# A change to a kernel

A Trainium2 kernel in Tile. Each change is traced through the code before it is run; then its result is given, and at the end why.

## The inputs

From the reference program:

~~~python
D_MODEL = 1024
BATCH = 1
SEQ = 256
DEPTH = 2
N_MIXERS = 2
ATTN_HEADS = 16
ATTN_HEAD_DIM = D_MODEL // ATTN_HEADS
ROT_DIM = ATTN_HEAD_DIM // 4
ROPE_THETA = 500000.0
MOBA_BLOCK = 256
MOBA_TOPK = 3
Q_CHUNK = 64
MLSTM_HEADS = 8
MLSTM_QK_DIM = D_MODEL // (2 * MLSTM_HEADS)
MLSTM_V_DIM = D_MODEL // MLSTM_HEADS
MLSTM_CHUNK = 64
GATE_SOFTCAP = 15.0
MLSTM_IN_WIDTH = 2 * MLSTM_HEADS * MLSTM_QK_DIM + MLSTM_HEADS * MLSTM_V_DIM + D_MODEL + 2 * MLSTM_HEADS
D_FF = ((8 * D_MODEL + 3 * 256 - 1) // (3 * 256)) * 256
RMS_EPS = 1e-6
kernel_name = "hybrid_moba_mlstm_swiglu"
_drawn_inputs = setup_inputs
def setup_inputs(seed: int = 0) -> dict:
    key = jax.random.key(seed)
    ks = jax.random.split(key, 16)
    n_attn = (DEPTH + 1) // 2
    n_mlstm = DEPTH // 2
    out_scale = (2 * DEPTH) ** -0.5
    def dense(k, shape, fan_in, scale=1.0):
        return jax.random.normal(k, shape, jnp.float32) * (scale * fan_in ** -0.5)
    def gain(k, shape):
        return 1.0 + 0.02 * jax.random.normal(k, shape, jnp.float32)
    x = jax.random.normal(ks[0], (BATCH, SEQ, D_MODEL), jnp.float32)
    attn_norm = gain(ks[1], (n_attn, D_MODEL))
    attn_w_qkv = dense(ks[2], (n_attn, D_MODEL, 3 * D_MODEL), D_MODEL)
    attn_w_o = dense(ks[3], (n_attn, D_MODEL, D_MODEL), D_MODEL, out_scale)
    mlstm_norm = gain(ks[4], (n_mlstm, D_MODEL))
    mlstm_w_in = dense(ks[5], (n_mlstm, D_MODEL, MLSTM_IN_WIDTH), D_MODEL)
    i_bias = 0.1 * jax.random.normal(ks[6], (n_mlstm, MLSTM_HEADS), jnp.float32)
    f_bias = (jnp.linspace(3.0, 6.0, MLSTM_HEADS, dtype=jnp.float32)[None, :]
              + 0.1 * jax.random.normal(ks[7], (n_mlstm, MLSTM_HEADS), jnp.float32))
    mlstm_b_gates = jnp.concatenate([i_bias, f_bias], axis=-1)
    mlstm_head_norm = gain(ks[8], (n_mlstm, D_MODEL))
    mlstm_w_out = dense(ks[9], (n_mlstm, D_MODEL, D_MODEL), D_MODEL, out_scale)
    ffn_norm = gain(ks[10], (DEPTH, D_MODEL))
    ffn_w_gate_up = dense(ks[11], (DEPTH, D_MODEL, 2 * D_FF), D_MODEL)
    ffn_w_down = dense(ks[12], (DEPTH, D_FF, D_MODEL), D_FF, out_scale)
    final_norm = gain(ks[13], (D_MODEL,))
    return {"x": x, "attn_norm": attn_norm, "attn_w_qkv": attn_w_qkv, "attn_w_o": attn_w_o,
            "mlstm_norm": mlstm_norm, "mlstm_w_in": mlstm_w_in, "mlstm_b_gates": mlstm_b_gates,
            "mlstm_head_norm": mlstm_head_norm, "mlstm_w_out": mlstm_w_out,
            "ffn_norm": ffn_norm, "ffn_w_gate_up": ffn_w_gate_up, "ffn_w_down": ffn_w_down,
            "final_norm": final_norm}
def setup_inputs(seed=0):
    import zlib
    import numpy as np
    out = dict(_drawn_inputs(seed))
    spreads = {}
    factors = {'attn_norm': 8.0,
     'mlstm_norm': 4.339,
     'mlstm_head_norm': 8.0,
     'ffn_norm': 4.773,
     'final_norm': 2.739}
    for name, (base, spread) in spreads.items():
        noise = np.random.default_rng([zlib.crc32(name.encode()), seed]).standard_normal(out[name].shape)
        drawn = base * np.exp(spread * noise) if base else spread * noise
        out[name] = __import__('jax').numpy.asarray(drawn.astype(out[name].dtype))
    for name, factor in factors.items():
        out[name] = (out[name] * factor).astype(out[name].dtype)
    return out
~~~

## The kernel

This version passes the check below. Parts that the changes do not touch are left out, as marked.

~~~python
# ... lines 1 to 4 stand in the diff
from concourse import mybir
from concourse._compat import with_exitstack
F32 = mybir.dt.float32
F32R = mybir.dt.float32r
BF16 = mybir.dt.bfloat16
AF = mybir.ActivationFunctionType
ALU = mybir.AluOpType
PSUM = bass.MemoryType.PSUM
P = 128
S = 256
NF = 8
# ... lines 16 to 29 stand in the diff
    def outer(name):
        return [(name + "*", k, 0) for k in range(NF)]
    def ffn(l):
        n = outer(f"gu{l}")
        nd = 0
        for j in range(4, NJ):
            while nd <= j - LAG and j >= 6:
                n.append((f"d{l}", nd // 2, nd % 2))
                nd += 1
            n += each(f"gu{l}", [j])
        return n + [(f"d{l}", i // 2, i % 2) for i in range(nd, NJ)]
    n = outer("aqk") + each("av", (0, 1)) + each("aqk", (4, 5, 6)) + each("av", (2,)) + each("aqk", (7,))
    n += each("av", (3,)) + each("ao", range(4)) + ffn(0)
    n += outer("mqk") + each("mv", (0, 1)) + each("mo", (0, 1)) + each("mv", (2, 3)) + each("mo", (2, 3))
# ... lines 44 to 56 stand in the diff
    acc_pool = ctx.enter_context(tc.tile_pool(name="acc", bufs=4, space=PSUM))
    ctx.enter_context(tc.manual_schedule(engines={mybir.EngineType.PE}))
    def ps_tile():
        return ps_pool.tile([P, 512], F32, name="ps", tag="ps")
    def acc_tile():
        return acc_pool.tile([P, 512], F32, name="acc", tag="acc")
    warm = const.tile([P, S], BF16, name="warm")
    nc.gpsimd.memset(warm, 0.0)
    wps = acc_tile()
    for _ in range(WARM):
# ... lines 67 to 89 stand in the diff
        for c in range(len(split), min(upto, len(names))):
# ... lines 91 to 97 stand in the diff
                    n0.feed(c)
            split[c] = (wh, wl)
    def unit(name, i, h, look=LOOK):
        c = index[(name, i, h)]
        prefetch(c + 1 + look)
        return split[c]
# ... lines 104 to 106 left out
    ident = tab_t[:, C_ID:C_ID + P]
    meancol = const.tile([P, 1], F32, name="meancol")
    nc.gpsimd.memset(meancol, 1.0 / 1024.0)
    mhalf = const.tile([P, 2], F32, name="mhalf")
    nc.gpsimd.memset(mhalf, -0.5)
    def mm(o, lhsT, rhs, start, stop):
        nc.tensor.matmul(o, lhsT=lhsT, rhs=rhs, start=start, stop=stop, skip_group_check=True)
    def mm3(o, a, b, start, stop):
        mm(o, a[0], b[0], start, False)
        mm(o, a[0], b[1], False, False)
        mm(o, a[1], b[0], False, stop)
    class Norm:
        def __init__(self, col):
            self.col = col
            self.h = xp.tile([P, NF, S], F32R, name="xh", tag="xh")
            self.l = xp.tile([P, NF, S], F32R, name="xl", tag="xl")
            self.ssum = None
            self.order = ExitStack()
        def feed(self, f):
            wc = vt[:, self.col + f:self.col + f + 1]
            nc.scalar.activation(self.h[:, f], X[:, f], AF.Copy, scale=wc)
            nc.vector.scalar_tensor_tensor(out=self.l[:, f], in0=X[:, f], scalar=wc,
                                           in1=self.h[:, f].bitcast(F32), op0=ALU.mult, op1=ALU.subtract)
        def square(self, f):
            if self.ssum is None:
                self.ssum = sm.tile([P, S], F32, name="ssum", tag="ssum", bufs=1)
                nc.gpsimd.tensor_mul(self.ssum, X[:, f], X[:, f])
            else:
                sq = sm.tile([P, S], F32, name="sq", tag="sq")
                nc.gpsimd.tensor_mul(sq, X[:, f], X[:, f])
                nc.gpsimd.tensor_add(self.ssum, self.ssum, sq)
        def mean(self):
            ms = acc_tile()
# ... lines 140 to 144 left out
        def rows(self):
            pb = acc_tile()
            for t in range(2):
                nc.tensor.transpose(pb[:, t * P:(t + 1) * P], self.r[:, t:t + 1].to_broadcast([P, P]), ident)
            self.R = sm.tile([P, S], F32, name="R", tag="R")
            nc.scalar.copy(self.R, pb[:, 0:S])
        def R2(self):
            return self.R.unsqueeze(1).to_broadcast([P, 2, S])
        def x(self, f):
            return (self.h[:, f], self.l[:, f])
        def xt(self, f, t):
            return (self.h[:, f, t * P:(t + 1) * P], self.l[:, f, t * P:(t + 1) * P])
    def pair_block(name, i, n, bank):
        for k in range(NF):
            if k % 4 == 0:
                u = unit(name, i, k // 4)
            for g in range(2):
                o = (k % 4) * S + g * P
                mm3(bank[:, g * S:(g + 1) * S], (u[0][:, o:o + P], u[1][:, o:o + P]), n.x(k),
                    k == 0 and g == 0, k == NF - 1)
            yield
    def first_block(name, n):
        banks = [ps_tile() for _ in range(4)]
        for k in range(NF):
            u = unit(name + "*", k, 0)
            for i in range(4):
                for g in range(2):
                    o = i * S + g * P
                    mm3(banks[i][:, g * S:(g + 1) * S], (u[0][:, o:o + P], u[1][:, o:o + P]), n.x(k),
# ... lines 174 to 185 stand in the diff
                u = unit(name, i0 + k // 4, k // 2 % 2)
            for t in range(2):
# ... lines 188 to 214 stand in the diff
        for f in fs:
            o = f * P
            mm3(acc[f // 2][:, (f % 2) * S:(f % 2 + 1) * S], (u[0][:, o:o + P], u[1][:, o:o + P]), rhs,
                first and f % 2 == 0, last)
    def out_steps(acc, name, i, src):
        for b in range(4):
            if i == 0:
                acc.append(acc_tile())
            if b == 0:
                u, rhs = unit(name, i // 2, i % 2), src.pop(i)
            out_tiles(acc, u, rhs, i == 0, False, fs=(2 * b, 2 * b + 1))
            yield
    def residual(acc, b):
# ... lines 228 to 293 stand in the diff
    nc.gpsimd.tensor_copy(idb, ident)
    triu = tab_t[:, C_TRIU:C_TRIU + P]
    tris = tab_t[:, C_TRIS:C_TRIS + P]
    sel = const.tile([P, 8], F32R, name="sel")
    nc.gpsimd.tensor_copy(sel, tab_t[:, C_ID2:C_ID2 + 8])
    AR = const.tile([P, 384], F32R, name="AR")
    nc.gpsimd.memset(AR.bitcast(F32), 0.0)
    def stacks(pool, mv, bufs, ubufs=2):
        u = pool.tile([P, 1024], F32R, name="u", tag="u", bufs=ubufs)
        nc.scalar.copy(u[:, 0:512], mv)
        nc.vector.tensor_sub(u[:, 512:1024], mv, u[:, 0:512].bitcast(F32))
        st = pool.tile([P, 2, 768], F32R, name="stk", tag="stk", bufs=bufs)
        for hh in range(2):
            r = slice(hh * 64, hh * 64 + 64)
            nc.sync.dma_start(out=st[0:64, hh].bitcast(F32), in_=u[r, 0:768].bitcast(F32))
            nc.sync.dma_start(out=st[64:128, hh, 0:512].bitcast(F32), in_=u[r, 512:1024].bitcast(F32))
            nc.sync.dma_start(out=st[64:128, hh, 512:768].bitcast(F32), in_=u[r, 0:256].bitcast(F32))
        return st
    def dots(o, T, a0, na, m0, nm):
        a = T[:, 256 + a0:256 + a0 + na]
        mm(o, a, T[:, m0:m0 + nm], True, False)
        mm(o, a, T[:, 512 + m0:512 + m0 + nm], False, True)
    with ExitStack() as actx:
        ap = actx.enter_context(tc.tile_pool(name="attn", bufs=3))
        ap1 = actx.enter_context(tc.tile_pool(name="attn1", bufs=1))
# ... lines 319 to 322 left out
        VT = ap1.tile([P, 2, 16, P], F32R, name="VT")
        swap = [8 + i if i < 8 else i - 8 if i < 16 else i for i in range(32)]
        st = {}
        def rotary(hp, bank):
            b3 = bank.rearrange("p (g t) -> p g t", g=2)
# ... lines 328 to 365 stand in the diff
            pt = pr.pop(h)
# ... lines 367 to 372 stand in the diff
            nc.vector.tensor_sub(pl, tp[:, 0:384], ph.bitcast(F32))
            pT[h] = (ph, pl)
        ot = {}
        pair = {}
        def values(h):
            hp, hh = h // 2, h % 2
            if hh == 0:
                pair[hp] = ps_tile()
            po = pair[hp]
            c = hh * S
            a = pT.pop(h)
            mm(po[:, c:c + S], VT[:, 0, h], a[0][:, 0:S], True, False)
            mm(po[:, c:c + S], VT[:, 0, h], a[1][:, 0:S], False, False)
            mm(po[:, c + P:c + S], VT[:, 1, h], a[0][:, S:384], False, False)
# ... lines 387 to 392 stand in the diff
                nc.scalar.copy(o[r, :], po[q, hh * S:(hh + 1) * S])
                nc.vector.tensor_add(o[r, :], po[r, hh * S:(hh + 1) * S], o[r, :])
            oh = ap.tile([P, S], F32R, name="oh", tag="oh", bufs=4)
            ol = ap.tile([P, S], F32R, name="ol", tag="ol", bufs=4)
            nc.scalar.copy(oh, o)
            nc.vector.tensor_sub(ol, o, oh.bitcast(F32))
            ot[hp] = (oh, ol)
# ... lines 400 to 423 stand in the diff
                                 n.R2())
            s = fp.tile([P, S], F32, name="sil", tag="sil", bufs=2)
            nc.scalar.activation(s, t[:, 0:S], AF.Silu)
            hd = fp.tile([P, S], F32, name="hd", tag="hd", bufs=2)
            nc.vector.tensor_mul(hd, s, t[:, S:512])
            hh = fp.tile([P, S], F32R, name="hh", tag="hh", bufs=7)
            hl = fp.tile([P, S], F32R, name="hl", tag="hl", bufs=7)
            nc.scalar.copy(hh, hd)
            nc.vector.tensor_sub(hl, hd, hh.bitcast(F32))
            hid[j] = (hh, hl)
        banks = first_block(f"gu{l}", n)
        for j in range(4):
# ... lines 436 to 444 stand in the diff
                down(nd)
                nd += 1
            b = ps_tile() if j > 4 else acc_tile()
# ... lines 448 to 458 stand in the diff
        mp = mctx.enter_context(tc.tile_pool(name="ml", bufs=2))
        m1 = mctx.enter_context(tc.tile_pool(name="ml1", bufs=1))
        VV = m1.tile([P, 2, 8, 258], F32R, name="VV")
        nc.gpsimd.memset(VV[:, :, :, 128:129].bitcast(F32), 1.0)
        nc.gpsimd.memset(VV[:, :, :, 257:258].bitcast(F32), 0.0)
        og = m1.tile([P, 2, 1024], F32, name="og")
        nc.scalar.activation(dummy, dummy, AF.Exp)
        banks = first_block("mqk", n)
        mst = {}
        for hp in range(4):
            qkt = m1.tile([P, 512], F32, name=f"mqk{hp}")
            nc.vector.tensor_mul(qkt.rearrange("p (g t) -> p g t", g=2),
                                 banks[hp].rearrange("p (g t) -> p g t", g=2), n.R2())
# ... lines 472 to 480 stand in the diff
                vh = VV[:, t, 4 * i:4 * i + 4, 0:P]
                vl = VV[:, t, 4 * i:4 * i + 4, 129:257]
                nc.scalar.activation(vh, src, AF.Copy, scale=n.r[:, t:t + 1])
                nc.vector.scalar_tensor_tensor(out=vl, in0=src, scalar=n.r[:, t:t + 1], in1=vh.bitcast(F32),
                                               op0=ALU.mult, op1=ALU.subtract)
        G = m1.tile([P, 2, 16], F32, name="G")
        logf = m1.tile([P, 2, 8], F32, name="logf")
        bias = m1.tile([P, 3, 8], F32, name="bias")
        em = m1.tile([P, 2, 8], F32, name="em")
# ... lines 490 to 499 stand in the diff
            e = m1.tile([P, 2, 8], F32, name="ge")
            nc.vector.scalar_tensor_tensor(out=e, in0=gf, scalar=-1.0, in1=gf, op0=ALU.mult, op1=ALU.max)
            nc.scalar.activation(e, e, AF.Exp, scale=-1.0)
            d = m1.tile([P, 2, 8], F32, name="gd")
            z = m1.tile([P, 2, 8], F32, name="gz")
            nc.vector.tensor_scalar(d, e, 2.0, None, op0=ALU.add)
            nc.vector.reciprocal(d, d)
            nc.vector.tensor_mul(z, e, d)
            z2 = m1.tile([P, 2, 8], F32, name="gz2")
            nc.vector.tensor_mul(z2, z, z)
            p = m1.tile([P, 2, 8], F32, name="gpoly")
            nc.gpsimd.tensor_scalar(p, z2, 2.0 / 15.0, 2.0 / 13.0, op0=ALU.mult, op1=ALU.add)
            for c in (11, 9, 7, 5, 3, 1):
                nc.gpsimd.tensor_mul(p, p, z2)
                nc.gpsimd.tensor_scalar(p, p, 2.0 / c, None, op0=ALU.add)
            nc.gpsimd.tensor_mul(p, p, z)
            nc.vector.scalar_tensor_tensor(out=logf, in0=gf, scalar=0.0, in1=p, op0=ALU.min, op1=ALU.subtract)
        zrow = m1.tile([8, S], F32, name="zrow")
        nc.gpsimd.memset(zrow, 0.0)
        mrow = m1.tile([8, S], F32, name="mrow")
        frow = m1.tile([8, S], F32, name="frow")
        def gates_2():
            fp = ps_tile()
            mm(fp[:, 0:16], triu, logf.rearrange("p a b -> p (a b)"), True, True)
# ... lines 524 to 530 left out
            rows = m1.tile([8, 512], F32, name="rows", tag="rows")
            nc.scalar.copy(rows, rp[0:8, :])
            nc.vector.tensor_tensor_scan(mrow, rows[:, 0:S], rows[:, S:512], 0.0, ALU.add, ALU.max)
            for t in range(2):
                sl = slice(t * P, (t + 1) * P)
# ... lines 536 to 541 left out
        def gates_3():
# ... lines 543 to 547 left out
        def heads_e(h):
            ep = ps_tile()
            mm(ep[:, 0:384], sel[:, h:h + 1].to_broadcast([P, P]), AR, True, False)
            mm(ep[:, 0:S], idb, emask, False, True)
            E = mp.tile([P, 384], F32, name="E", tag="E", bufs=2)
            for i, b in enumerate((1, 0, 2)):
                nc.scalar.activation(E[:, i * P:(i + 1) * P], ep[:, i * P:(i + 1) * P], AF.Exp,
                                     bias=bias[:, b, h:h + 1])
            pmat[h] = E
        def heads_a(h):
            E = pmat[h]
            T = mst[h // 2][:, h % 2]
            sp = ps_tile()
            dots(sp[:, P:384], T, 0, P, 0, S)
            dots(sp[:, 0:P], T, P, P, P, P)
            nc.vector.scalar_tensor_tensor(out=E, in0=sp[:, 0:384], scalar=0.125, in1=E, op0=ALU.mult, op1=ALU.mult)
            ph = mp.tile([P, 384], F32R, name="mph", tag="mph", bufs=3)
            pl = mp.tile([P, 384], F32R, name="mpl", tag="mpl", bufs=3)
            nc.scalar.copy(ph, E)
            nc.vector.tensor_sub(pl, E, ph.bitcast(F32))
            pmat[h] = (ph, pl)
        ym = {}
        hpre = {}
        def heads_b(h, t):
            if t == 0:
                hpre[h] = (mp.tile([P, 2, 129], F32, name="hpre", tag="hpre", bufs=2),
                           sm.tile([P, 8], F32, name="hsc", tag="hsc", bufs=3))
            ph, pl = pmat[h]
            hp_, sc = hpre[h]
            sq = mp.tile([P, P], F32, name="hsq", tag="hsq", bufs=1)
            ssq, d2, rs = sc[:, 0:2], sc[:, 2:4], sc[:, 4:6]
            blocks = ((P, 0),) if t == 0 else ((S, 0), (0, 1))
            nb = ps_tile()
            for i, (o, s) in enumerate(blocks):
                mm(nb[:, 0:258], ph[:, o:o + P], VV[:, s, h], i == 0, False)
                mm(nb[:, 0:258], pl[:, o:o + P], VV[:, s, h], False, i == len(blocks) - 1)
            nc.scalar.copy(hp_[:, t], nb[:, 128:257])
            nc.vector.tensor_add(hp_[:, t, 1:129], nb[:, 0:P], hp_[:, t, 1:129])
            nc.scalar.activation(sq, hp_[:, t, 1:129], AF.Square, scale=128.0 ** -0.5, accum_out=ssq[:, t:t + 1])
            if t == 0:
                return
            nc.vector.tensor_mul(d2, hp_[:, :, 0], hp_[:, :, 0])
            nc.vector.tensor_tensor(out=d2, in0=d2, in1=em[:, :, h], op=ALU.max)
            nc.vector.scalar_tensor_tensor(out=rs, in0=d2, scalar=EPS, in1=ssq, op0=ALU.mult, op1=ALU.add)
            nc.gpsimd.tensor_tensor(out=rs, in0=rs, in1=mhalf, op=ALU.pow)
            y = mp.tile([P, 2, P], F32, name="y", tag="y", bufs=3)
            for t in range(2):
                nc.vector.scalar_tensor_tensor(out=y[:, t], in0=hp_[:, t, 1:129], scalar=rs[:, t:t + 1],
                                               in1=og[:, t, h * P:(h + 1) * P], op0=ALU.mult, op1=ALU.mult)
            ym[h] = y
        yt = {}
        def heads_c(h):
            y = ym.pop(h)
            tp = ps_tile()
            for t in range(2):
                nc.tensor.transpose(tp[:, t * P:(t + 1) * P], y[:, t], ident)
            yh = mp.tile([P, S], F32R, name="yh", tag="yh", bufs=5)
            yl = mp.tile([P, S], F32R, name="yl", tag="yl", bufs=5)
            hn = vt[:, V_HEAD + h:V_HEAD + h + 1]
            nc.scalar.activation(yh, tp[:, 0:S], AF.Copy, scale=hn)
            nc.vector.scalar_tensor_tensor(out=yl, in0=tp[:, 0:S], scalar=hn, in1=yh.bitcast(F32), op0=ALU.mult,
                                           op1=ALU.subtract)
            yt[h] = (yh, yl)
        def o_evict(i, banks):
            rh = sm.tile([P, 2], F32, name="rh", tag="rh")
            nc.vector.tensor_scalar(rh, n.r, 0.5, None, op0=ALU.mult)
            for t in range(2):
                o = og[:, t, i * 512:(i + 1) * 512]
# ... lines 616 to 638 stand in the diff
def _tables():
    import numpy as np
    t = np.zeros((P, C_END), np.float32)
    pos = np.arange(S, dtype=np.float32)
    inv = np.float32(500000.0) ** (-np.arange(0, 16, 2, dtype=np.float32) / np.float32(16))
    ang = pos[:, None] * inv.astype(np.float32)[None, :]
    cos, sin = np.cos(ang).T, np.sin(ang).T
# ... lines 646 to 651 left out
    i, j = np.arange(P)[:, None], np.arange(P)[None, :]
    t[:, C_AMASK + P:C_AMASK + S] = np.where(j <= i, 0.0, -1e30)
    t[:, C_ID:C_ID + P] = np.eye(P)
    t[:, C_EMASK:C_EMASK + S] = np.tile(np.where(i <= j, 0.0, -30000.0), (1, 2))
# ... lines 656 to 661 left out
def _chunks(d):
# ... lines 663 to 671 left out
    def rows(a, i, h):
# ... lines 673 to 679 left out
    for n, i, h in unit_names():
        if n.endswith("*"):
            a, ca, cb = pairs[n[:-1]]
            c = np.stack([a[i * P:(i + 1) * P, c0:c0 + 512].reshape(P, 4, P) for c0 in (ca, cb)], axis=2)
            c = c.reshape(P, 1024)
        elif n in pairs:
            a, ca, cb = pairs[n]
            c = pair(a, ca + i * P, cb + i * P, h)
        elif n == "av":
            c = wide(wq, 2048, i, h)
        elif n == "ao":
            c = rows(wo, i, h)
        elif n == "mv":
            c = wide(wi, 1024, i, h)
        elif n == "mo":
            c = wide(wi, 2048, i, h)
        elif n == "mout":
            c = rows(wu, i, h)
        else:
            c = rows(d["ffn_w_down"][int(n[1])], i, h)
        out.append(c)
    return np.stack(out)
def kernel(**inputs):
    import numpy as np
    import concourse.bacc as bacc
    from concourse.bass_utils import run_bass_kernel_spmd
    d = {k: np.asarray(v) for k, v in inputs.items()}
    def col(v):
# ... lines 708 to 729 stand in the diff
~~~

## The check

Each version is built for the chip and then run in the instruction-level simulator with its race detector on. The run must end, and the outputs must be finite and agree with the reference within bounds. A version can fail by a data race, a semaphore race, a deadlock, NaN or inf, wrong values, a read of memory that it has not written, or a refusal by the build. The simulator fills memory that was never written with NaN and refuses most reads of bytes that still belong to an earlier tile. Tile gives a tile its slot at its first write; tiles of one tag take their slots in the order in which the code first writes them, while other ready work may be reordered; a deadlock over slots is found when the kernel is built.

## Change 1, to the kernel above

~~~diff
--- before.py
+++ after.py
@@ -1,4 +1,5 @@
 from contextlib import ExitStack
+from heapq import heappop, heappush
 from itertools import islice
 import concourse.bass as bass
 import concourse.tile as tile
@@ -16,14 +17,18 @@
 NJ = 22
 EPS = 1e-6
 LOOK = 4
+WBUFS = 8
 RAW = 4
 LAG = 5
-WARM = 20
-A_START, A_STEP, A_T, A_V, A_V8 = 24, 3.0, 7, 11, 66
+WARM = 16
+P_POOL = ()
+A_D1, A_D2, A_D3, A_D4, A_D5, A_D6, A_R, A_S = 1, 4, 1, 1, 1, 1, 3, 4
+MAN = {mybir.EngineType.DVE, mybir.EngineType.Activation}
+A_START, A_STEP, A_T, A_V, A_V8 = 26, 3.0, 9, 16, 66
 M_START, M_STEP, M_A, M_B, M_C, M_G2, M_G3 = 32, 5.0, 2, 8, 18, 22, 26
 C_COS, C_SIN, C_AMASK, C_ID = 0, 256, 512, 768
 C_EMASK, C_TRIU, C_TRIS, C_ID2, C_END = 896, 1152, 1280, 1408, 1416
-V_ATTN, V_FFN0, V_MLSTM, V_FFN1, V_FINAL, V_HEAD, V_BIAS, V_END = 0, 8, 16, 24, 32, 40, 48, 64
+V_ATTN, V_FFN0, V_MLSTM, V_FFN1, V_HEAD, V_BIAS, V_END = 0, 8, 16, 24, 32, 40, 56
 def unit_names():
     def each(name, ids):
         return [(name, i, h) for i in ids for h in range(2)]
@@ -44,13 +49,13 @@
     n += each("mout", range(4)) + ffn(1)
     return n
 @with_exitstack
-def trunk_kernel(ctx: ExitStack, tc: tile.TileContext, x, w, wg, vec, tab, out):
+def trunk_kernel(ctx: ExitStack, tc: tile.TileContext, x, w, wg, fw, tab, out):
     nc = tc.nc
     names = unit_names()
     index = {n: i for i, n in enumerate(names)}
     const = ctx.enter_context(tc.tile_pool(name="const", bufs=1))
     raw_pool = ctx.enter_context(tc.tile_pool(name="raw", bufs=RAW))
-    w_pool = ctx.enter_context(tc.tile_pool(name="wsplit", bufs=8))
+    w_pool = ctx.enter_context(tc.tile_pool(name="wsplit", bufs=WBUFS))
     xp = ctx.enter_context(tc.tile_pool(name="xp", bufs=1))
     sm = ctx.enter_context(tc.tile_pool(name="small", bufs=2))
     ps_pool = ctx.enter_context(tc.tile_pool(name="ps", bufs=4, space=PSUM))
@@ -67,23 +72,25 @@
         nc.tensor.matmul(wps[:, 0:S], lhsT=warm[:, 0:P], rhs=warm, start=True, stop=True)
     dummy = const.tile([P, 1], F32, name="dummy")
     nc.scalar.activation(dummy, warm[:, 0:1], AF.Exp)
-    X = xp.tile([P, NF, S], F32, name="X")
-    vt = const.tile([P, V_END], F32, name="vt")
+    XV = xp.tile([P, V_END + NF * S], F32, name="XV")
+    vt = XV[:, 0:V_END]
+    X = XV[:, V_END:].rearrange("p (f t) -> p f t", f=NF)
     tab_t = const.tile([P, C_END], F32, name="tab_t")
     raws = []
     split = {}
+    def pieces(c):
+        return (slice(0, S), slice(S, 1024)) if c == 0 else (slice(0, 1024),)
     def load(upto):
         while len(raws) < min(upto, len(names)):
             c = len(raws)
             raw = raw_pool.tile([P, 1024], F32, name="raw", tag="raw")
-            o = 0
-            if c == 0:
-                nc.sync.dma_start(out=raw[:, 0:S], in_=w[c][:, 0:S])
-                o = S
             if c < NF:
-                nc.sync.dma_start(out=X[:, c], in_=x[:, c])
-            nc.sync.dma_start(out=raw[:, o:], in_=w[c][:, o:])
-            if c == 3:
+                o = V_END + c * S
+                o = slice(o if c else 0, o + S)
+                nc.sync.dma_start(out=XV[:, o], in_=x[:, o])
+            for sl in pieces(c):
+                nc.sync.dma_start(out=raw[:, sl], in_=w[c][:, sl])
+            if c == 5:
                 nc.sync.dma_start(out=tab_t, in_=tab)
             raws.append(raw)
     def prefetch(upto):
@@ -91,7 +98,8 @@
             load(c + RAW - 1)
             wh = w_pool.tile([P, 1024], F32R, name="wh", tag="wh")
             wl = w_pool.tile([P, 1024], F32R, name="wl", tag="wl")
-            for sl in (slice(0, S), slice(S, 1024)) if c == 0 else (slice(0, 1024),):
+            cuts = (0, S, 512, 1024) if c == 0 else (0, 512, 1024) if c == 1 else (0, 1024)
+            for sl in map(slice, cuts, cuts[1:]):
                 nc.scalar.copy(wh[:, sl], raws[c][:, sl])
                 nc.vector.tensor_sub(wl[:, sl], raws[c][:, sl], wh[:, sl].bitcast(F32))
                 if c < NF and sl.start == 0:
@@ -174,12 +182,12 @@
                         k == 0 and g == 0, k == NF - 1)
             if k == 0:
                 n.order.close()
-            if k == 5:
+            if k == (5 if n is n0 else 4):
                 n.mean()
             if k == 6:
                 n.rows()
         return banks
-    def tok_block(name, i0, n, evict):
+    def tok_block(name, i0, n, evict, later):
         banks = [acc_tile() for _ in range(2)]
         for k in range(NF):
             if k % 2 == 0:
@@ -188,27 +196,38 @@
                 wh, wl = (a[:, (k % 2) * 512:(k % 2 + 1) * 512] for a in u)
                 mm3(banks[t], n.xt(k, t), (wh, wl), k == 0, k == NF - 1)
                 yield
-        evict(i0 // 2, banks)
+        later(evict, i0 // 2, banks)
     class Stream:
         def __init__(self, *gens):
             self.gens = list(gens)
-        def fill(self, steps):
-            while steps > 0 and self.gens:
+            self.pos = 0
+            self.queue = []
+            self.count = 0
+        def at(self, pos, f, *args):
+            heappush(self.queue, (pos, self.count, f, args))
+            self.count += 1
+        def later(self, d, f, *args):
+            self.at(self.pos + d, f, *args)
+        def step(self):
+            while self.gens:
                 ready, gen = self.gens[0]
                 if not ready():
-                    return
+                    return False
                 self.gens[0] = (always, gen)
-                if next(gen, self) is self:
-                    self.gens.pop(0)
-                else:
-                    steps -= 1
-        def run(self, events):
-            done = 0
-            for at, f in sorted(events, key=lambda e: e[0]):
-                self.fill(at - done)
-                done = max(done, at)
-                f()
-            self.fill(1000)
+                if next(gen, self) is not self:
+                    self.pos += 1
+                    return True
+                self.gens.pop(0)
+            return False
+        def run(self):
+            while self.queue:
+                if self.pos < self.queue[0][0] and self.step():
+                    continue
+                pos, _, f, args = heappop(self.queue)
+                self.pos = max(self.pos, pos)
+                f(*args)
+            while self.step():
+                pass
     def always():
         return True
     def out_tiles(acc, u, rhs, first, last, fs=range(NF)):
@@ -228,66 +247,56 @@
         xs = X[:, 2 * b:2 * b + 2].rearrange("p f t -> p (f t)")
         nc.vector.tensor_add(xs, xs, acc[b])
     def finish(acc, steps, col):
-        n = Norm(col) if col is not None else None
-        if n is not None:
-            n.order.enter_context(
-                tc.manual_schedule(engines={mybir.EngineType.DVE, mybir.EngineType.Activation}))
+        n = Norm(col)
+        n.order.enter_context(tc.manual_schedule(engines={mybir.EngineType.DVE, mybir.EngineType.Activation}))
         for b in range(4):
             for i, (u, rhs) in enumerate(steps):
                 out_tiles(acc, u, rhs, False, i == len(steps) - 1, fs=(2 * b, 2 * b + 1))
             residual(acc, b)
-            if n is None:
-                final_part(b)
-            elif b > 0:
+            if b > 0:
                 n.feed(2 * b - 2)
                 n.feed(2 * b - 1)
-        if n is not None:
-            n.feed(6)
-            n.feed(7)
-            for f in range(NF):
-                n.square(f)
+        n.feed(6)
+        n.feed(7)
+        for f in range(NF):
+            n.square(f)
         return n
-    fin = {}
-    def final_part(b):
-        xs = X[:, 2 * b:2 * b + 2].rearrange("p f t -> p (f t)")
-        if b in (0, 3):
-            fin[b] = sm.tile([P, 512], F32, name="fss", tag=f"fss{b}", bufs=1)
-            nc.scalar.activation(fin[b], xs, AF.Square)
-        else:
-            sq = sm.tile([P, 512], F32, name="fsq", tag="fsq", bufs=1)
-            nc.scalar.activation(sq, xs, AF.Square)
-            nc.vector.tensor_add(fin[0], fin[0], sq)
-        if b < 3:
-            return
-        ms = ps_tile()
-        for i, p in enumerate((0, 3)):
-            for t in range(2):
-                for g in range(2):
-                    mm(ms[:, t:t + 1], fin[p][:, g * S + t * P:g * S + (t + 1) * P], meancol,
-                       i == 0 and t == 0 and g == 0, i == 1 and g == 1)
-        r = sm.tile([P, 2], F32, name="r", tag="r")
-        nc.vector.tensor_scalar(r, ms[:, 0:2], EPS, None, op0=ALU.add)
-        nc.gpsimd.tensor_tensor(out=r, in0=r, in1=mhalf, op=ALU.pow)
-        pb = ps_tile()
+    def tok_tiles(acc, u, h, t, c, last):
+        sl, cs = slice(t * P, (t + 1) * P), slice(c * 512, (c + 1) * 512)
+        mm3(acc[2 * t + c], (h[0][:, sl], h[1][:, sl]), (u[0][:, cs], u[1][:, cs]), False, last)
+    def finish_last(acc, steps, fwb, fp):
         for t in range(2):
-            nc.tensor.transpose(pb[:, t * P:(t + 1) * P], r[:, t:t + 1].to_broadcast([P, P]), ident)
-        for f in range(NF):
-            nc.vector.scalar_tensor_tensor(out=X[:, f], in0=X[:, f], scalar=vt[:, V_FINAL + f:V_FINAL + f + 1],
-                                           in1=pb[:, 0:S], op0=ALU.mult, op1=ALU.mult)
-            if f % 2:
-                nc.sync.dma_start(out=out[:, f - 1:f + 1], in_=X[:, f - 1:f + 1])
+            ss = sm.tile([P, 4], F32, name="ss", tag="fss")
+            y = fp.tile([P, 1024], F32, name="yout", tag="yout")
+            for c in range(2):
+                cs = slice(c * 512, (c + 1) * 512)
+                for i, (u, h) in enumerate(steps):
+                    tok_tiles(acc, u, h, t, c, i == len(steps) - 1)
+                sq = fp.tile([P, 512], F32, name="fsq", tag="fsq")
+                nc.scalar.activation(sq, acc[2 * t + c], AF.Square, scale=1.0 / 32.0, accum_out=ss[:, c:c + 1])
+                if c == 0:
+                    nc.vector.tensor_mul(y[:, cs], acc[2 * t], fwb[:, cs])
+            nc.vector.scalar_tensor_tensor(out=ss[:, 2:3], in0=ss[:, 0:1], scalar=EPS, in1=ss[:, 1:2],
+                                           op0=ALU.add, op1=ALU.add)
+            nc.gpsimd.tensor_tensor(out=ss[:, 3:4], in0=ss[:, 2:3], in1=mhalf[:, 0:1], op=ALU.pow)
+            for c in range(2):
+                cs = slice(c * 512, (c + 1) * 512)
+                if c == 0:
+                    nc.scalar.activation(y[:, cs], y[:, cs], AF.Copy, scale=ss[:, 3:4])
+                else:
+                    nc.vector.scalar_tensor_tensor(out=y[:, cs], in0=acc[2 * t + 1], scalar=ss[:, 3:4],
+                                                   in1=fwb[:, cs], op0=ALU.mult, op1=ALU.mult)
+                nc.sync.dma_start(out=out[t * P:(t + 1) * P, cs], in_=y[:, cs])
     n = n0 = Norm(V_ATTN)
-    nc.sync.dma_start(out=vt, in_=vec)
     prefetch(NF - 1)
     for f in range(NF):
         n.square(f)
     banks = first_block("aqk", n)
     gw = const.tile([P, NF, 16], F32, name="gw")
     nc.sync.dma_start(out=gw, in_=wg)
-    gwh = const.tile([P, NF, 16], F32R, name="gwh")
-    gwl = const.tile([P, NF, 16], F32R, name="gwl")
-    nc.scalar.copy(gwh, gw)
-    nc.vector.tensor_sub(gwl, gw, gwh.bitcast(F32))
+    gws = const.tile([P, NF, 32], F32R, name="gws")
+    nc.scalar.copy(gws[:, :, 0:16], gw)
+    nc.vector.tensor_sub(gws[:, :, 16:32], gw, gws[:, :, 0:16].bitcast(F32))
     emask = const.tile([P, S], BF16, name="emask")
     nc.gpsimd.tensor_copy(emask, tab_t[:, C_EMASK:C_EMASK + S])
     idb = const.tile([P, P], BF16, name="idb")
@@ -328,38 +337,47 @@
             qk = ap.tile([P, 512], F32, name="qk", tag="qk", bufs=2)
             sh = ap.tile([P, 512], F32, name="sh", tag="sh", bufs=2)
             qk3, sh3 = (a.rearrange("p (g t) -> p g t", g=2) for a in (qk, sh))
+            nc.vector.stream_shuffle(sh, bank, swap)
             nc.vector.tensor_mul(qk3, b3, Cr.unsqueeze(1).to_broadcast([P, 2, S]))
-            nc.vector.stream_shuffle(sh, bank, swap)
             nc.gpsimd.tensor_mul(sh3, sh3, Sr.unsqueeze(1).to_broadcast([P, 2, S]))
             nc.gpsimd.tensor_add(qk, qk, sh)
-            st[hp] = stacks(ap, qk, 3)
+            def stack():
+                st[hp] = stacks(ap, qk, 3)
+            main.later(A_S, stack)
         def v_evict(n0, banks):
             for t in range(2):
+                dst = VT[:, t, n0 * 8:n0 * 8 + 8].rearrange("p (h two) d -> p h (two d)", two=2)
+                hi = dst.rearrange("p h (c d) -> p h c d", d=64)[:, :, 0::3]
                 src = banks[t].rearrange("p (h two d) -> p h two d", two=2, d=64)
-                dst = VT[:, t, n0 * 8:n0 * 8 + 8].rearrange("p (h two) d -> p h two d", two=2)
+                nc.scalar.activation(hi, src, AF.Copy, scale=n.r[:, t:t + 1])
                 for o in range(2):
-                    hs, ls = slice(o * 64, o * 64 + 64), slice(64 - o * 64, 128 - o * 64)
-                    nc.scalar.activation(dst[:, :, o, hs], src[:, :, o], AF.Copy, scale=n.r[:, t:t + 1])
-                    nc.vector.scalar_tensor_tensor(out=dst[:, :, o, ls], in0=src[:, :, o], scalar=n.r[:, t:t + 1],
-                                                   in1=dst[:, :, o, hs].bitcast(F32), op0=ALU.mult,
-                                                   op1=ALU.subtract)
+                    nc.vector.scalar_tensor_tensor(out=dst[:, :, 64 + o * 64:128 + o * 64], in0=src[:, :, o],
+                                                   scalar=n.r[:, t:t + 1], in1=hi[:, :, o].bitcast(F32),
+                                                   op0=ALU.mult, op1=ALU.subtract)
         pr = {}
         def scores(h):
             T = st[h // 2][:, h % 2]
             sc = ps_tile()
             dots(sc[:, 0:P], T, 0, P, 0, P)
             dots(sc[:, P:384], T, P, P, 0, S)
+            main.later(A_D1, softmax, h, sc)
+        def softmax(h, sc):
             mx = sm.tile([P, 2], F32, name="mx", tag="mx", bufs=3)
             ss = sm.tile([P, 2], F32, name="ss", tag="ss", bufs=3)
-            pt = ap.tile([P, 384], F32, name="p", tag="p", bufs=4)
-            for t, sl, ms in ((0, slice(0, P), slice(P, S)), (1, slice(P, 384), slice(0, S))):
+            pt = ap.tile([P, 384], F32, name="p", tag="p", bufs=5)
+            for t, sl, ms in ((1, slice(P, 384), slice(0, S)), (0, slice(0, P), slice(P, S))):
                 nc.vector.tensor_tensor_reduce(out=pt[:, sl], in0=sc[:, sl], in1=amask[:, ms], scale=-0.125,
                                                scalar=3.0e38, op0=ALU.add, op1=ALU.min, accum_out=mx[:, t:t + 1])
                 nc.scalar.activation(pt[:, sl], pt[:, sl], AF.Exp, bias=mx[:, t:t + 1], scale=-1.0,
                                      accum_out=ss[:, t:t + 1])
+            main.later(A_D2, normalize, h, pt, ss)
+        def normalize(h, pt, ss):
             nc.vector.reciprocal(ss, ss)
             for t, sl in ((0, slice(0, P)), (1, slice(P, 384))):
-                nc.gpsimd.tensor_scalar(pt[:, sl], pt[:, sl], ss[:, t:t + 1], None, op0=ALU.mult)
+                if t in P_POOL:
+                    nc.gpsimd.tensor_scalar(pt[:, sl], pt[:, sl], ss[:, t:t + 1], None, op0=ALU.mult)
+                else:
+                    nc.scalar.activation(pt[:, sl], pt[:, sl], AF.Copy, scale=ss[:, t:t + 1])
             pr[h] = pt
         pT = {}
         def transposes(h):
@@ -367,6 +385,8 @@
             tp = ps_tile()
             for i in range(3):
                 nc.tensor.transpose(tp[:, i * P:(i + 1) * P], pt[:, i * P:(i + 1) * P], ident)
+            main.later(A_D3, halves, h, tp)
+        def halves(h, tp):
             ph = ap.tile([P, 384], F32R, name="ph", tag="ph", bufs=3)
             pl = ap.tile([P, 384], F32R, name="pl", tag="pl", bufs=3)
             nc.scalar.copy(ph, tp[:, 0:384])
@@ -387,6 +407,8 @@
             mm(po[:, c + P:c + S], VT[:, 1, h], a[1][:, S:384], False, True)
             if hh == 0:
                 return
+            main.later(A_D4, heads_out, hp, po)
+        def heads_out(hp, po):
             o = ap.tile([P, S], F32, name="o", tag="o", bufs=2)
             for hh in range(2):
                 r, q = slice(hh * 64, hh * 64 + 64), slice(64 - hh * 64, 128 - hh * 64)
@@ -400,24 +422,28 @@
         def qk(hp):
             b = ps_tile()
             yield from pair_block("aqk", hp, n, b)
-            rotary(hp, b)
-        for hp in range(4):
-            rotary(hp, banks[hp])
+            main.later(A_D5, rotary, hp, b)
         acc = []
-        v1 = tok_block("av", 2, n, v_evict)
-        main = Stream((always, tok_block("av", 0, n, v_evict)), *[(always, qk(hp)) for hp in (4, 5, 6)],
+        v1 = tok_block("av", 2, n, v_evict, lambda *a: main.later(A_D6, *a))
+        main = Stream((always, tok_block("av", 0, n, v_evict, lambda *a: main.later(A_D6, *a))), *[(always, qk(hp)) for hp in (4, 5, 6)],
                       (always, islice(v1, 8)), (always, qk(7)), (always, v1),
                       *[((lambda hp=hp: hp in ot), out_steps(acc, "ao", hp, ot)) for hp in range(7)])
-        ev = []
+        for hp in range(4):
+            main.at(A_R * hp, rotary, hp, banks[hp])
         for h in range(16):
             s0 = A_START + A_STEP * h
-            ev.append((s0, lambda h=h: scores(h)))
-            ev.append((s0 + A_T, lambda h=h: transposes(h)))
-            ev.append((max(s0 + A_V, A_V8 if h >= 8 else 0), lambda h=h: values(h)))
-        main.run(ev)
+            main.at(s0, scores, h)
+            main.at(s0 + A_T, transposes, h)
+            main.at(max(s0 + A_V, A_V8 if h >= 8 else 0), values, h)
+        with tc.manual_schedule(engines=MAN):
+            main.run()
         n = finish(acc, [(unit("ao", 3, 1), ot.pop(7))], V_FFN0)
     def ffn(l, n, fp, col):
         hid = {}
+        last_phase = col is None
+        if last_phase:
+            fwb = fp.tile([P, 1024], F32, name="fwb", bufs=1)
+            nc.sync.dma_start(out=fwb, in_=fw)
         def post(j, bank):
             t = fp.tile([P, 512], F32, name="tgu", tag="tgu", bufs=2)
             nc.vector.tensor_mul(t.rearrange("p (g t) -> p g t", g=2), bank.rearrange("p (g t) -> p g t", g=2),
@@ -436,9 +462,22 @@
             post(j, banks[j])
         acc = []
         def down(j):
+            u = unit(f"d{l}", j // 2, j % 2)
             if not acc:
                 acc.extend(acc_tile() for _ in range(4))
-            out_tiles(acc, unit(f"d{l}", j // 2, j % 2), hid.pop(j), j == 0, False)
+                if last_phase:
+                    for b in range(4):
+                        t, c = b // 2, b % 2
+                        for i in range(4):
+                            nc.tensor.matmul(acc[b][:, i * P:(i + 1) * P], lhsT=X[:, 4 * c + i, t * P:(t + 1) * P],
+                                             rhs=ident, start=i == 0, stop=False, is_transpose=True,
+                                             skip_group_check=True)
+            if last_phase:
+                for b in range(4):
+                    tok_tiles(acc, u, hid[j], b // 2, b % 2, False)
+                hid.pop(j)
+            else:
+                out_tiles(acc, u, hid.pop(j), j == 0, False)
         nd = 0
         for j in range(4, NJ):
             while nd <= j - LAG and j >= 6:
@@ -448,11 +487,14 @@
             for _ in pair_block(f"gu{l}", j, n, b):
                 pass
             post(j, b)
-        last = (NJ - 1,) if col is not None else (NJ - 2, NJ - 1)
+        last = (NJ - 2, NJ - 1) if last_phase else (NJ - 1,)
         while nd < last[0]:
             down(nd)
             nd += 1
-        return finish(acc, [(unit(f"d{l}", j // 2, j % 2), hid.pop(j)) for j in last], col)
+        steps = [(unit(f"d{l}", j // 2, j % 2), hid.pop(j)) for j in last]
+        if last_phase:
+            return finish_last(acc, steps, fwb, fp)
+        return finish(acc, steps, col)
     with tc.tile_pool(name="ffn0", bufs=2) as fp:
         n = ffn(0, n, fp, V_MLSTM)
     with ExitStack() as mctx:
@@ -472,9 +514,10 @@
             mst[hp] = qkt
         gp = acc_tile()
         for k in range(NF):
-            mm3(gp[0:16, 0:S], (gwh[:, k], gwl[:, k]), n.x(k), k == 0, k == NF - 1)
-        graw = m1.tile([16, S], F32, name="graw", tag="rows")
-        nc.scalar.copy(graw, gp[0:16, 0:S])
+            for i in range(2):
+                mm(gp[0:32, 0:S], gws[:, k], n.x(k)[i], k == 0 and i == 0, k == NF - 1 and i == 1)
+        graw = m1.tile([32, S], F32, name="graw", tag="rows")
+        nc.scalar.copy(graw, gp[0:32, 0:S])
         def v_evict2(i, banks):
             for t in range(2):
                 src = banks[t].rearrange("p (h d) -> p h d", d=P)
@@ -490,10 +533,13 @@
         def gates_1():
             tp = ps_tile()
             for t in range(2):
-                nc.tensor.transpose(tp[:, t * 16:(t + 1) * 16], graw[:, t * P:(t + 1) * P], ident[0:16, 0:16])
-            for t in range(2):
-                nc.vector.scalar_tensor_tensor(out=G[:, t], in0=tp[:, t * 16:(t + 1) * 16], scalar=n.r[:, t:t + 1],
+                nc.tensor.transpose(tp[:, t * 32:(t + 1) * 32], graw[:, t * P:(t + 1) * P], ident[0:32, 0:32])
+            for t in range(2):
+                g = tp[:, t * 32:(t + 1) * 32]
+                nc.vector.scalar_tensor_tensor(out=G[:, t], in0=g[:, 0:16], scalar=n.r[:, t:t + 1],
                                                in1=vt[:, V_BIAS:V_BIAS + 16], op0=ALU.mult, op1=ALU.add)
+                nc.vector.scalar_tensor_tensor(out=G[:, t], in0=g[:, 16:32], scalar=n.r[:, t:t + 1],
+                                               in1=G[:, t], op0=ALU.mult, op1=ALU.add)
             nc.scalar.activation(G, G, AF.Tanh, scale=1.0 / 15.0)
             nc.vector.tensor_scalar(G, G, 15.0, None, op0=ALU.mult)
             gf = G[:, :, 8:16]
@@ -616,23 +662,25 @@
                 nc.scalar.activation(o, banks[t], AF.Tanh, scale=rh[:, t:t + 1])
                 nc.vector.tensor_scalar(o, o, 0.5, 0.5, op0=ALU.mult, op1=ALU.add)
         acc = []
-        main = Stream((always, tok_block("mv", 0, n, v_evict2)), (always, tok_block("mo", 0, n, o_evict)),
-                      (always, tok_block("mv", 2, n, v_evict2)), (always, tok_block("mo", 2, n, o_evict)),
+        main = Stream((always, tok_block("mv", 0, n, v_evict2, lambda *a: main.later(0, *a))), (always, tok_block("mo", 0, n, o_evict, lambda *a: main.later(0, *a))),
+                      (always, tok_block("mv", 2, n, v_evict2, lambda *a: main.later(0, *a))), (always, tok_block("mo", 2, n, o_evict, lambda *a: main.later(0, *a))),
                       *[((lambda h=h: h in yt), out_steps(acc, "mout", h, yt)) for h in range(7)])
         def m_stacks(hp):
             mst[hp] = stacks(mp, mst[hp], 2, 1)
-        ev = [(2, gates_1), (M_G2, gates_2), (M_G3, gates_3)]
+        main.at(2, gates_1)
+        main.at(M_G2, gates_2)
+        main.at(M_G3, gates_3)
         for hp in range(4):
-            ev.append((M_START + M_STEP * 2 * hp - 10, lambda hp=hp: m_stacks(hp)))
+            main.at(M_START + M_STEP * 2 * hp - 10, m_stacks, hp)
         for h in range(8):
             s0 = M_START + M_STEP * h
-            ev.append((s0, lambda h=h: heads_e(h)))
-            ev.append((s0 + M_A, lambda h=h: heads_a(h)))
+            main.at(s0, heads_e, h)
+            main.at(s0 + M_A, heads_a, h)
             s1 = max(s0 + M_B, 65 if h >= 4 else 0)
-            ev.append((s1, lambda h=h: heads_b(h, 0)))
-            ev.append((s1 + 2, lambda h=h: heads_b(h, 1)))
-            ev.append((max(s0 + M_C, s1 + 6), lambda h=h: heads_c(h)))
-        main.run(ev)
+            main.at(s1, heads_b, h, 0)
+            main.at(s1 + 2, heads_b, h, 1)
+            main.at(max(s0 + M_C, s1 + 6), heads_c, h)
+        main.run()
         n = finish(acc, [(unit("mout", 3, 1), yt.pop(7))], V_FFN1)
     with tc.tile_pool(name="ffn1", bufs=2) as fp:
         ffn(1, n, fp, None)
@@ -708,22 +756,21 @@
         return v.reshape(8, P).T
     vec = np.concatenate(
         [col(d["attn_norm"][0]), col(d["ffn_norm"][0]), col(d["mlstm_norm"][0]), col(d["ffn_norm"][1]),
-         col(d["final_norm"]), col(d["mlstm_head_norm"][0]),
+         col(d["mlstm_head_norm"][0]),
          np.broadcast_to(d["mlstm_b_gates"][0][None, :], (P, 16))], axis=1)
     arrays = {
-        "x": d["x"][0].T.reshape(NF, P, S).transpose(1, 0, 2),
+        "x": np.concatenate([vec, d["x"][0].T.reshape(NF, P, S).transpose(1, 0, 2).reshape(P, NF * S)], axis=1),
         "w": _chunks(d),
         "wg": d["mlstm_w_in"][0][:, 3072:3088].reshape(NF, P, 16).transpose(1, 0, 2),
-        "vec": vec,
+        "fw": np.broadcast_to(d["final_norm"][None, :], (P, 1024)),
         "tab": _tables(),
     }
     arrays = {k: np.ascontiguousarray(v) for k, v in arrays.items()}
     nc = bacc.Bacc("TRN2", target_bir_lowering=False, num_devices=1)
     args = [nc.dram_tensor(k, v.shape, mybir.dt.from_np(v.dtype), kind="ExternalInput").ap()
             for k, v in arrays.items()]
-    args.append(nc.dram_tensor("out", (P, NF, S), F32, kind="ExternalOutput").ap())
+    args.append(nc.dram_tensor("out", (S, 1024), F32, kind="ExternalOutput").ap())
     with tile.TileContext(nc, schedule_with_timeline_sim=True) as tc:
         trunk_kernel(tc, *args)
     r = run_bass_kernel_spmd(nc, [arrays], core_ids=[0])
-    o = np.asarray(r.results[0]["out"])
-    return np.ascontiguousarray(o.transpose(1, 0, 2).reshape(1024, S).T).reshape(1, S, 1024)
+    return np.asarray(r.results[0]["out"]).reshape(1, S, 1024)
~~~

### Trace

1. Hunks, in diff order.
   - Constants: `WARM` 16, `A_*` delays, `MAN`; `V_FINAL` is dropped and `V_END` becomes 56.
   - `XV` [128, 2104] replaces `X` and `vt`. The x DMA per chunk carries flat columns. `tab_t` is loaded at c == 5.
   - `prefetch` cuts chunks 0 and 1 finer. `n.mean()` moves to k == 4 except for `n0`.
   - `tok_block` defers its evict. `Stream` becomes a heap of positions.
   - `finish` drops the final path; `finish_last` and `tok_tiles` are new (tags `yout`, `fsq`, `fss`, `fwb`).
   - `gwh`/`gwl` become `gws` [128, 8, 32].
   - Attention: evictions move into later events, `p` gets 5 slots, `v_evict` is reshaped, and `main.run()` sits under manual DVE and Activation order.
   - `ffn(1)` transposes X into `acc`. Gates use 32 rows. The mLSTM uses the new events. Host arrays and output layout change.

2. Does every `vt` column survive? The seven names take 0, 8, 16, 24, 32, 40, 56. Host `vec` holds five 8-wide columns and a 16-wide bias, so 56. For c = 0 the DMA covers `slice(0, 312)`, and for c = 7 `slice(1848, 2104)`; X and vt are filled completely. `n0.feed(0)` reads `vt` after that DMA in code order, and Tile tracks it.

3. Is `tab_t` read before its load? `prefetch(NF - 1)` at c = 6 calls `load(9)`, which passes c = 5. The first printed reader is `n.rows()` at k == 6 or the `emask` copy, both later. Lines 104 to 106 are left out; the visible `ident` is only a view. The cut lists cover 0..1024 and only the first has `start == 0`, so `feed` runs once per chunk.

4. Does the heap lose events? `run` ends with `while self.step(): pass`, after which a pushed event would never run. In attention the streams reach v1's end at position 16+24+8+8+8 = 64 while values(15) waits at 71+16 = 87. In the mLSTM the last tok_block ends at 64 and heads_c(7) is at 85. Every `later` is therefore popped. One extra step of the next generator is taken before an evict, because `step` falls through after exhaustion; that only opens two more of the four `acc` slots.

5. Are tiles ready for their events? Stacks are made at 4, 7, 10, 13, then for qk(4..7) at 29, 37, 45, 61. scores(0) is at 26, scores(8) at 50, scores(14) at 68. For head h with s0 = 26+3h: softmax s0+1, normalize s0+5, transposes s0+9, halves s0+10, values s0+16. `pr` and `pT` are set before they are popped. v_evict(1) comes at 65, and values(8) at 66.

6. With PE, DVE and Activation all in code order, can slots of `ps` deadlock? The live count is needed. qk banks live 16–25, 24–33, 32–41, 48–57. `sc` and `tp` live from s0 and s0+9 for one position; `po` lives from an even values to heads_out, four positions (42–46, 48–52, 54–58).
   - At 25 and 33 two qk banks overlap, with at most `sc` beside them: scores(2) at 32 gives qk5, qk6, sc(2), three.
   - At 41: qk6, sc(5), tp(2), three.
   - At 54: values(4) has a lower heap count than softmax(9) and halves(6), so qk7, sc(9), tp(6) and po2 are all live. That is four, exactly the pool.
   - At 56: qk7, sc(10), tp(7), po2, four again.
   - The four first_block banks go by rotary at 0, 3, 6, 9, before qk(4) at 16.
   No fifth is ever needed, so code order itself satisfies the slots.

7. Other slots in that region. `p`: softmax(h) at s0+1 finds only h-1 and h-2 alive; 5 suffice. `ss`: two alive of 3. `ph`: values(h-2) at s0+10 precedes halves(h) by count. `oh` (4): heads_out at 46, 52, 58, 64, 70; ao steps for hp 0 run 64–68, so the fifth finds a slot. `qk` (2): rotary(2) at 6 follows stack(0) at 4; rotary(3) at 9 follows stack(1) at 7.

8. `stk` has 3 slots: the DMAs of hp = 3 wait for scores(1) at 29. Does an in-order engine wait behind them? `u` (2 slots) for hp 5 at 37 needs those DMAs, and scores(1) is already issued before it. hp 4 at 29 reuses the `u` of hp 2, whose DMA had a slot; hp 6 at 45 needs scores(3) at 35; hp 7 at 61 needs scores(5) at 41. The chain points backwards. Weight tiles: unit c fetches up to c+4, and c-4's matmuls precede it in code.

9. `v_evict` layout: `dst` is [128, 4, 256]; `0::3` selects 64-column pieces 0 and 3, the even head's 0:64 and the odd head's 64:128. Lows land at 64:128 and 128:192, the remaining pieces, as the removed `hs`/`ls` gave. Shapes match [128, 4, 2, 64].

10. Does `acc` in the last phase accumulate properly? Four transposes per bank, `start=i == 0`, then matmuls with start False. The Trainium skill's PSUM page says `first_mm` clears the whole bank's bits and that an fp32 transpose, unlike a narrow one, sets its outputs' bits. Transposes 1–3 therefore overwrite clear columns, and later `mm3` adds on all 512. Input and output are fp32. The block is lhsT.T @ ident: tokens of t by features 512c+128i, which matches `tok_tiles`' `u[:, cs]`, 512 fp32 wide, one bank.

11. `finish_last`: Square with scale 1/32 sums x²/1024, and both halves plus EPS form the mean. The pow runs on gpsimd in SBUF only. Each VectorE instruction has one PSUM tensor, `fwb` being SBUF and DMA-written at the start of `ffn`. y half 0 is multiplied by fw then r, half 1 by both. Both `out` halves are stored for both t. Tile serialises ACT and DVE on the bank.

12. Gates: `gws` rows 0–15 carry hi and 16–31 lo, each against both halves of x; `graw`[32, 256] is transposed with `ident[0:32, 0:32]`, and G adds both parts times r plus bias once. For the mLSTM, o_evict for the upper heads is queued at 64 and heads_b(4) at 65, so `og` and `VV` are written first.

13. Space: `small` loses three 2 KiB tiles and `attn` gains 1.5 KiB. `ffn1` gains 16 KiB on about 22, well below the attention pools. Decline where it was fullest.

14. `mean` at k == 4 needs one `acc` tile; the residuals that free the previous four are emitted in `finish`. The order stack is closed at k == 0 as before.

15. Weighing: no step leaves a fault. The riskiest access is the accumulation onto transposed X in `acc`, closed by `start=i == 0` over fp32 data; next is the full use of four `ps` slots under manual order. The forecast is a pass, with residual risk in slot order inside the builder.

Verdict before the run: it passes the check (chance of passing: 82 in 100).

### Result

The version passed the check.

## Why change 1 passed

A near version deadlocked:

~~~text
DeadlockException: Deadlock detected!
Tile raw_591 (needed by I-592, InstDMACopy from kernel.py::92) is waiting for a slot of tag 'raw' (without tag= or offset=, a tile's tag is its name) of pool 'raw' (bufs=4); all of that tag's slots are held by raw_415, raw_479, raw_509, raw_553.
Tile qk_503 (needed by I-506, InstTensorTensor from kernel.py::341) is waiting for a slot of tag 'qk' (without tag= or offset=, a tile's tag is its name) of pool 'attn' (bufs=2); all of that tag's slots are held by qk_471, qk_491.
If the tiles on a line above must be live at the same time, raise bufs= for their tag or give some of them another tag.
[cut]
~~~

From that version to this one:

~~~diff
--- before.py
+++ after.py
@@ -23,5 +23,5 @@
 WARM = 16
 P_POOL = ()
-A_D1, A_D2, A_D3, A_D4, A_D5, A_D6, A_R, A_S = 1, 4, 1, 1, 1, 1, 2, 5
+A_D1, A_D2, A_D3, A_D4, A_D5, A_D6, A_R, A_S = 1, 4, 1, 1, 1, 1, 3, 4
 MAN = {mybir.EngineType.DVE, mybir.EngineType.Activation}
 A_START, A_STEP, A_T, A_V, A_V8 = 26, 3.0, 9, 16, 66
~~~

The deciding place is the two-slot `qk` tag, because `with tc.manual_schedule(engines=MAN)` keeps VectorE and ScalarE in code order. `rotary` first-writes a `qk` tile, and only the deferred `stack()` reads it for the last time, through `nc.scalar.copy(u[:, 0:512], mv)` and `nc.vector.tensor_sub(u[:, 512:1024], mv, ...)`.

The check's slot rule plus this code order decide the case: the third `rotary` must come after the first `stack`, or its write waits on a release queued behind it on the same engine.

With `A_R, A_S` = 3, 4, the rotaries fall at 0, 3, 6, 9 and their stacks at 4, 7, 10, 13. So `rotary(2)` at 6 follows `stack(0)` at 4, and `rotary(3)` at 9 follows `stack(1)` at 7. The later ones, at 25, 33, 41 and 57, have their stacks four positions on, so they stay clear.

The near version has 2, 5: rotaries at 0, 2, 4, 6 and the first stack at 5. `rotary(2)` precedes it. The message fits: `qk_503` waits while `qk_471` and `qk_491` hold both slots, likely the tiles of hp 2, 0 and 1. The full `raw` tag is likely downstream, since `prefetch` also needs the two ordered engines.

The trace in hindsight. The forecast was right. Step 7 decided it: "rotary(2) at 6 follows stack(0) at 4; rotary(3) at 9 follows stack(1) at 7", although step 15 ranked other places as riskier.

False, step 4: the extra step "only opens two more of the four `acc` slots". `tok_block` yields after t = 0 and `out_steps` after b = 0, so one `acc` tile is first-written; from av 0 the next generator writes a `ps` tile instead.

False, step 11: "Each VectorE instruction has one PSUM tensor". The one that adds `EPS` into `ss[:, 2:3]` has none.

Step 3 rested partly on left-out lines. It also names the wrong call: `load(6)` at c = 3 already issues `tab_t`, and `load(9)` at c = 6 adds only chunk 8; its conclusion stands. Step 12 is loose: the hi and lo halves are columns 0:16 and 16:32 of `gws`, and become rows only in `gp` and `graw`. The pass settles, for the checker, the builder's slot order that step 15 left open and the X transposes accumulated in `acc`. No chip run is shown.

To carry over. When a consumer is deferred by an event delay on engines held to code order, compute the event positions and check that the release of the oldest slot comes before the first write that needs it: here the third `rotary` against the first `stack` for `bufs=2`.
